# A change to a kernel

A Trainium2 kernel in Tile. Each change is traced through the code before it is run; then its result is given, and at the end why.

## The inputs

From the reference program:

~~~python
D_MODEL = 1024
BATCH = 1
SEQ = 256
DEPTH = 1
MIX_W = D_MODEL
HEAD_DIM = 64
ATTN_W = MIX_W // 2
N_ATTN_HEADS = ATTN_W // HEAD_DIM
N_KV_HEADS = 2
KV_W = N_KV_HEADS * HEAD_DIM
WINDOW = 128
BLOCK = 128
RET_W = MIX_W - ATTN_W
N_RET_HEADS = 4
RET_HEAD_DIM = RET_W // N_RET_HEADS
RET_CHUNK = 128
IN_W = ATTN_W + 2 * KV_W + 4 * RET_W
D_FF = 2816
CONV_WIDTH = 3
RMS_EPS = 1e-6
GN_EPS = 1e-6
MASK_VALUE = -1e30
CHUNK = 64
N_HEADS_A = 4
HEAD_DIM_A = 64
WIDTH_A = N_HEADS_A * 2 * HEAD_DIM_A
Q_BLOCK = 128
N_HEADS_B = 8
HEAD_DIM_B = 64
WIDTH_B = N_HEADS_B * HEAD_DIM_B
N_PREV_CHUNKS = 8
REL_CLIP = 128
IN_COLS = 3 * WIDTH_A + 3 * WIDTH_B + 2 * D_MODEL
N_EXPERTS = 32
TOP_K = 4
D_FF_2 = 1024
SWIGLU_ALPHA = 1.702
SWIGLU_LIMIT = 7.0
EXPERT_BLOCK = 128
DEEPNORM_ALPHA = (2 * DEPTH) ** 0.25
DEEPNORM_BETA = (8 * DEPTH) ** -0.25
LN_EPS = 1e-5
_drawn_inputs = setup_inputs
def setup_inputs(seed=0):
    out = dict(first_inputs(seed))
    for name, value in second_inputs(seed + 1).items():
        if name != "x":
            out[name + "_2"] = value
    return out
def setup_inputs(seed=0):
    import zlib
    import numpy as np
    out = dict(_drawn_inputs(seed))
    spreads = {}
    factors = {'mix_post_norm': 2.766,
     'ffn_pre_norm': 2.836,
     'conv_b': 5.997,
     'ffn_post_norm': 4.146,
     'b_gate_2': 8.0,
     'lambda_q1_2': 8.0,
     'lambda_k1_2': 8.0,
     'lambda_q2_2': 64.0,
     'lambda_k2_2': 52.688,
     'subln_w_2': 7.486,
     'rel_bias_2': 8.0,
     'w_branch_b_2': 2.949,
     'ln1_b_2': 2.677,
     'b_router_2': 19.418,
     'b_exp_in_2': 26.366,
     'b_exp_out_2': 8.0,
     'ln2_b_2': 2.85}
    for name, (base, spread) in spreads.items():
        noise = np.random.default_rng([zlib.crc32(name.encode()), seed]).standard_normal(out[name].shape)
        drawn = base * np.exp(spread * noise) if base else spread * noise
        out[name] = __import__('jax').numpy.asarray(drawn.astype(out[name].dtype))
    for name, factor in factors.items():
        out[name] = (out[name] * factor).astype(out[name].dtype)
    return out
~~~

## The kernel

This version passes the check below. Parts that the changes do not touch are left out, as marked.

~~~python
import math
from contextlib import ExitStack
import numpy as np
import concourse.bass as bass
import concourse.tile as tile
from concourse import mybir
F32 = mybir.dt.float32
F32R = mybir.dt.float32r
I32 = mybir.dt.int32
U32 = mybir.dt.uint32
AF = mybir.ActivationFunctionType
OP = mybir.AluOpType
AX = mybir.AxisListType
PSUM = bass.MemoryType.PSUM
D = 1024
S = 256
FF = 2816
NU = FF // 256
E = 32
K4 = 4
FIXED = 2
WIDE = (0, 1, 8, 9, 16, 17)
RING = 10
HALVES = 3
LOOK = 3
GRAIN = 2048
NATIVE_IN = (2,)
NATIVE = {128: (3,), 64: (3,)}
NPRE = 11 + 4 + 3 * NU + 20 + 4 + 4
ALPHA = 2.0 ** 0.25
LAM_INIT = 0.2
NEG = -1.0e30
C_MIXPRE, C_CONV, C_BGATE, C_SUBLN, C_LN1G, C_LN1B = 0, 8, 184, 200, 201, 209
NCOLV = 217
T_ID, T_U, T_IOTA, T_COS, T_SIN, T_DEC, T_SLIDE, T_ALIBI = 0, 128, 256, 512, 768, 1024, 2560, 2816
NTAB = 3840
class Stream:
    def __init__(self, nc, ring, halves, slots, look=1):
        self.nc, self.halves, self.slots = nc, halves, [s for s, _ in slots]
        self.plain = [n for _, n in slots]
        self.spare, self.free = ring[0], ring[1:]
        self.raw, self.loaded, self.used, self.cut = {}, 0, 0, 0
        self.held, self.parts = [], {}
        self.look, self.grain = look, 1024
    @staticmethod
    def tile(slot, dtype):
        return slot[0].tile([128, 2048], dtype, name=slot[1], tag=slot[1])
    def ahead(self, most=1000):
        while self.loaded < len(self.slots) and most and self.free:
            slot = self.free.pop(0)
            s = self.slots[self.loaded]
            t = self.tile(slot, F32)
            s = s() if callable(s) else s
            for c in range(0, 2048, 2048 if self.loaded else 1024):
                c = slice(c, c + (2048 if self.loaded else 1024))
                self.nc.sync.dma_start(t[:, c], s[:, c])
            self.raw[self.loaded] = t, slot
            self.loaded += 1
            most -= 1
    def split(self, most):
        for i in range(self.used, self.used + most):
            if i not in self.raw or i in self.parts or self.plain[i]:
                continue
            t, slot = self.raw[i]
            h = self.halves[self.cut % len(self.halves)].tile([128, 2048], F32R, name="wh")
            self.cut += 1
            l = self.tile(self.spare, F32R)
            for c in range(0, 2048, self.grain):
                c = slice(c, c + self.grain)
                self.nc.scalar.activation(h[:, c], t[:, c], AF.Copy)
                self.nc.vector.tensor_tensor(l[:, c], t[:, c], h[:, c].bitcast(F32), op=OP.subtract)
            self.parts[i], self.raw[i] = (h, l), (None, self.spare)
            self.spare = slot
    def next(self, ahead=None):
        if len(self.held) > 1:
            self.free.append(self.held.pop(0))
        self.ahead()
        self.split(1 + (self.look if ahead is None else ahead))
        t, slot = self.raw.pop(self.used)
        self.held.append(slot)
        self.used += 1
        return self.parts.pop(self.used - 1, t)
def caps(r):
    return 128 if r in WIDE else 64
def whole(c, i):
    return i - 8 in NATIVE[c] if i >= 8 else c == 64 and i % 2 == 1 and i // 2 in NATIVE_IN
def build(nc, tc, ctx, a, dbg=None):
    V, A, T, G = nc.vector, nc.scalar, nc.tensor, nc.gpsimd
    def pool(stack, name, bufs=1, **kw):
        return stack.enter_context(tc.tile_pool(name=name, bufs=bufs, **kw))
    def show(name, ap):
        if dbg is not None and name in dbg:
            nc.sync.dma_start(dbg[name], ap)
    keep = pool(ctx, "keep")
    ring = pool(ctx, "ring")
    halves = pool(ctx, "halves", HALVES)
    regs = {}
    def part(r, i):
        if r < FIXED:
            return a["wexp"][12 * r + i]
        def later():
            if r not in regs:
                regs[r] = nc.sync.value_load(ids[0:1, r:r + 1], min_val=0, max_val=E - 1)
            return a["wexp"][bass.ds(regs[r] * 12 + i, 1)].rearrange("o p c -> (o p) c")
        return later
    slots = [(a["wpre"][i], False) for i in range(NPRE)]
    slots += [(part(r, i), whole(caps(r), i)) for r in range(E) for i in range(12)]
    slots.append((a["rowv"][6:8, :].rearrange("r d -> (r d)")[None, :].to_broadcast([128, 2 * D]), True))
    ws = Stream(nc, [(ring, f"w{i}") for i in range(RING)], [halves] * HALVES, slots)
    ident = keep.tile([128, 128], F32)
    colv = keep.tile([128, NCOLV], F32)
    ones = keep.tile([128, 128], F32)
    V.memset(ones, 1.0)
    xp = ExitStack()
    xn = pool(xp, "xp", side="right").tile([128, 2, D], F32, name="xn")
    for t in range(2):
        nc.sync.dma_start(xn[:, t, :], a["x"][t * 128:(t + 1) * 128, :])
    ws.ahead(2)
    nc.scalar.dma_start(ident, a["tab"][:, T_ID:T_ID + 128])
    nc.scalar.dma_start(colv, a["colv"])
    def rsqrt(p, src, n, name):
        y = p.tile([128, n], F32, name=name)
        t = p.tile([128, n], F32, name=name + "t")
        m = p.tile([128, n], F32, name=name + "m")
        yi = y.bitcast(I32)
        V.tensor_scalar(yi, src.bitcast(I32), -0.5, float(0x5F3759DF), op0=OP.mult, op1=OP.add)
        V.tensor_scalar(m, src, -0.5, None, op0=OP.mult)
        for _ in range(3):
            if n == 1:
                V.tensor_scalar(t, y, y, m, op0=OP.mult, op1=OP.mult)
            else:
                V.tensor_tensor(t, y, y, op=OP.mult)
                V.tensor_tensor(t, t, m, op=OP.mult)
            V.scalar_tensor_tensor(y, t, 1.5, y, op0=OP.add, op1=OP.mult)
        return y
    def mean_square(p, s, junk, eps, name):
        ss = p.tile([128, 1], F32, name=name + "s")
        A.activation(junk, s, AF.Square, accum_out=ss)
        V.tensor_scalar(ss, ss, 1.0 / D, eps, op0=OP.mult, op1=OP.add)
        return rsqrt(p, ss, 1, name)
    def split(src, hi, lo):
        A.activation(hi, src, AF.Copy)
        V.tensor_tensor(lo, src, hi.bitcast(F32), op=OP.subtract)
    def split_scaled(src, scale, hi, lo):
        A.activation(hi, src, AF.Copy, scale=scale)
        V.scalar_tensor_tensor(lo, src, scale, hi.bitcast(F32), op0=OP.mult, op1=OP.subtract)
    def to_feature_major(ps, src, hi, lo, k0, nk, scale=None):
        if callable(scale):
            for k in range(k0, k0 + nk, 2):
                p = ps.tile([128, 2, 256], F32, name="b")
                for t in range(2):
                    for kk in range(2):
                        T.transpose(p[:, kk, t * 128:(t + 1) * 128], src(t, k + kk), ident)
                for kk in range(2):
                    split_scaled(p[:, kk, :], scale(k + kk), hi[:, k + kk, :], lo[:, k + kk, :])
            return
        for t in range(2):
            for k in range(k0, k0 + nk, 4):
                p = ps.tile([128, 4, 128], F32, name="b")
                for kk in range(4):
                    T.transpose(p[:, kk, :], src(t, k + kk), ident)
                h, l = (x[:, k:k + 4, t * 128:(t + 1) * 128] for x in (hi, lo))
                if scale is None:
                    split(p, h, l)
                else:
                    split_scaled(p, scale, h, l)
    def proj_t(ps, w, xh, xl, nk=8, m0=0, nm=2, cols=256):
        wh, wl = (x.rearrange("p (k c) -> p k c", k=nk) for x in w)
        p = ps.tile([128, nm, 256], F32, name="b")
        for i, (x, y) in enumerate(((wh, xh), (wl, xh), (wh, xl))):
            for m in range(nm):
                c = slice((m0 + m) * 128, (m0 + m + 1) * 128)
                for k in range(nk):
                    T.matmul(p[:, m, :], x[:, k, c], y[:, k, :], start=i == m == k == 0, stop=i == 2 and k == nk - 1,
                             skip_group_check=True)
        return p
    def proj_n(ps, w, xh, xl, c0=0, cols=256):
        wh, wl = (x.rearrange("p (k c) -> p k c", k=8) for x in w)
        p = ps.tile([128, 2, cols], F32, name="b")
        for i, (x, y) in enumerate(((xh, wh), (xl, wh), (xh, wl))):
            for t in range(2):
                r = slice(t * 128, (t + 1) * 128)
                for k in range(8):
                    T.matmul(p[:, t, :], x[:, k, r], y[:, k, c0:c0 + cols], start=i == t == k == 0,
                             stop=i == 2 and k == 7, skip_group_check=True)
        return p
    def rows_n(acc, w, xh, xl, k0, first, last):
        wh, wl = (x.rearrange("p (k c) -> p k c", k=2) for x in w)
        order = [(kk, t) for kk in range(2) for t in range(2)]
        if last:
            order.sort(key=lambda o: o[1])
        for kk, t in order:
                r = slice(t * 128, (t + 1) * 128)
                for j, (x, y) in enumerate(((xh, wh), (xh, wl), (xl, wh))):
                    for n in range(2):
                        T.matmul(acc[t][:, n, :], x[:, k0 + kk, r], y[:, kk, n * 512:(n + 1) * 512],
                                 start=first and kk == 0 and j == 0, stop=last and kk == 1 and j == 2)
    def sums(p):
        return [p.tile([128, 2, 512], F32, name=f"acc{t}") for t in range(2)]
    def bcast_row(p, r, name):
        t = p.tile([128, D], F32, name=name, bufs=1)
        nc.gpsimd.dma_start(t, a["rowv"][r:r + 1, :].to_broadcast([128, D]))
        return t
    def softmax_rows(p, s, nh, lo, n, sinks=None):
        mx = p.tile([128, nh], F32, name="mx")
        V.tensor_reduce(mx, s[:, :, lo:lo + n], axis=AX.X, op=OP.max)
        if sinks is not None:
            V.tensor_tensor(mx, mx, sinks, op=OP.max)
        nm = p.tile([128, nh], F32, name="nm")
        V.tensor_scalar(nm, mx, -1.0, None, op0=OP.mult)
        sm = p.tile([128, nh], F32, name="sm")
        for h in range(nh):
            A.activation(s[:, h, lo:lo + n], s[:, h, lo:lo + n], AF.Exp, bias=nm[:, h:h + 1],
                         accum_out=sm[:, h:h + 1])
        if sinks is not None:
            es = p.tile([128, nh], F32, name="es")
            V.tensor_tensor(es, sinks, mx, op=OP.subtract)
            A.activation(es, es, AF.Exp)
            V.tensor_tensor(sm, sm, es, op=OP.add)
        r = p.tile([128, nh], F32, name="rs")
        V.reciprocal(r, sm)
        return r
    def layer_norm(p, z, out, g, b, name):
        for t in range(2):
            st = p.tile([128, 2, 6], F32, name=name + f"st{t}")
            mv = p.tile([128, 2], F32, name=name + f"mv{t}")
            for n in range(2):
                V.bn_stats(st[:, n, :], z[t][:, n * 512:(n + 1) * 512])
            V.bn_aggr(mv, st.rearrange("p n s -> p (n s)"))
            ve = p.tile([128, 1], F32, name=name + f"ve{t}")
            V.tensor_scalar(ve, mv[:, 1:2], 1e-5, None, op0=OP.add)
            r = rsqrt(p, ve, 1, name + f"r{t}")
            V.scalar_tensor_tensor(out[:, t, :], z[t], mv[:, 0:1], g, op0=OP.subtract, op1=OP.mult)
            V.scalar_tensor_tensor(out[:, t, :], out[:, t, :], r, b, op0=OP.mult, op1=OP.add)
    def attention_pt(ps, p, pn, heads):
        pt = p.tile([128, len(heads), 384], F32, name="pt", bufs=2)
        for i, h in enumerate(heads):
            b = ps.tile([128, 384], F32, name="b")
            T.transpose(b[:, 0:128], pn[:, h, 0:128], ident)
            T.transpose(b[:, 128:256], pn[:, h, 128:256], ident)
            T.transpose(b[:, 256:384], pn[:, h, 256:384], ident)
            (A.copy if i % 2 else V.tensor_copy)(pt[:, i, :], b)
        return pt
    pre = ExitStack()
    act = pool(pre, "act", 2, side="right")
    ps = pool(pre, "ps", 4, space=PSUM)
    pacc = pool(pre, "pacc", 1, space=PSUM)
    st1 = ExitStack()
    def over_tokens(p, rs, name):
        b = ps.tile([128, 256], F32, name="b")
        for t, r in enumerate(rs):
            dg = p.tile([128, 128], F32, name="dg", bufs=2)
            V.tensor_scalar(dg, ident, r, None, op0=OP.mult)
            T.matmul(b[:, t * 128:(t + 1) * 128], ones, dg, start=True, stop=True)
        o = p.tile([128, 256], F32, name=name, bufs=1)
        A.copy(o, b)
        return o
    def over(x, n):
        return x[:, None, :].to_broadcast([128, n, 256])
    xh = act.tile([128, 8, 256], F32R, name="ah")
    xl = act.tile([128, 8, 256], F32R, name="al")
    to_feature_major(ps, lambda t, k: xn[:, t, k * 128:(k + 1) * 128], xh, xl, 0, 8,
                     lambda k: colv[:, C_MIXPRE + k:C_MIXPRE + k + 1])
    w1 = pool(st1, "w1", side="right")
    tab = w1.tile([128, 2304], F32, name="tab")
    nc.sync.dma_start(tab, a["tab"][:, T_COS:T_COS + 2304])
    cosT, sinT = tab[:, 0:256], tab[:, 256:512]
    decay = tab[:, 512:2048].rearrange("p (h c) -> p h c", h=4)
    slide = tab[:, 2048:2304]
    small = w1.tile([128, 8], F32, name="small")
    nc.sync.dma_start(small, a["small"][0:1, 0:8].to_broadcast([128, 8]))
    qa = w1.tile([128, 4, 256], F32, name="qa")
    sc = w1.tile([128, 8, 384], F32, name="sc")
    sq = sc.rearrange("p h c -> p (h c)")[:, 0:2 * D].rearrange("p (t d) -> p t d", t=2)
    for c in range(2):
        p = proj_t(ps, ws.next(), xh, xl)
        if c == 0:
            r0 = []
            for t in range(2):
                ss = w1.tile([128, 1], F32, name=f"r0{t}")
                A.activation(sq[:, t, :], xn[:, t, :], AF.Square, accum_out=ss)
                V.tensor_scalar(ss, ss, 1.0 / D, 1e-6, op0=OP.mult, op1=OP.add)
                r0.append(rsqrt(w1, ss, 1, f"r0{t}y"))
            rt = over_tokens(w1, r0, "rt")
        V.tensor_tensor(qa[:, 2 * c:2 * c + 2, :], p, over(rt, 2), op=OP.mult)
    V.tensor_tensor(tab[:, 0:512].rearrange("p (i c) -> p i c", i=2), tab[:, 0:512].rearrange("p (i c) -> p i c", i=2),
                    over(rt, 2), op=OP.mult)
    w = ws.next()
    ka = w1.tile([128, 256], F32, name="ka")
    va = w1.tile([128, 2, 128], F32, name="va")
    p = proj_t(ps, w, xh, xl, nm=1)
    V.tensor_tensor(ka, p[:, 0, :], rt, op=OP.mult)
    p = proj_n(ps, w, xh, xl, c0=128, cols=128)
    for t in range(2):
        A.activation(va[:, t, :], p[:, t, :], AF.Copy, scale=r0[t])
    def scores(q, k, tabfn, s):
        for m0 in (0, 2):
            for i in range(2):
                rr = slice(i * 64, (i + 1) * 64)
                tb = tabfn(m0, i)
                o = s[:, 2 * m0 + i:2 * m0 + i + 3:2, :]
                b = ps.tile([128, 2, 256], F32, name="b")
                for j in range(2):
                    T.matmul(b[:, j, :], q[rr, m0 + j, 128:256], k(rr, m0 + j, 256), start=True, stop=True)
                V.scalar_tensor_tensor(o[:, :, 128:384], b, 0.125, tb, op0=OP.mult, op1=OP.add)
                b = ps.tile([128, 2, 128], F32, name="b")
                for j in range(2):
                    T.matmul(b[:, j, :], q[rr, m0 + j, 0:128], k(rr, m0 + j, 128), start=True, stop=True)
                V.scalar_tensor_tensor(o[:, :, 0:128], b, 0.125, tb[:, :, 128:256], op0=OP.mult, op1=OP.add)
    scores(qa, lambda rr, m, n: ka[rr, 0:n], lambda m, i: slide[:, None, :].to_broadcast([128, 2, 256]), sc)
    rot = {}
    for nm in ("q", "k"):
        eo = []
        for i in range(2):
            p = proj_t(ps, ws.next(), xh, xl)
            eo.append(p)
        e, o = eo
        cb = cosT[:, None, :].to_broadcast([128, 2, 256])
        sb = sinT[:, None, :].to_broadcast([128, 2, 256])
        re = w1.tile([128, 2, 256], F32, name="re" + nm)
        ro = w1.tile([128, 2, 256], F32, name="ro" + nm)
        t1 = w1.tile([128, 2, 256], F32, name="t1")
        V.tensor_tensor(re, e, cb, op=OP.mult)
        V.tensor_tensor(t1, o, sb, op=OP.mult)
        V.tensor_tensor(re, re, t1, op=OP.subtract)
        V.tensor_tensor(ro, o, cb, op=OP.mult)
        t1 = w1.tile([128, 2, 256], F32, name="t1")
        V.tensor_tensor(t1, e, sb, op=OP.mult)
        V.tensor_tensor(ro, ro, t1, op=OP.add)
        rot[nm] = (re, ro)
    def attn_finish(s, nh_sinks):
        r1 = softmax_rows(w1, s, 8, 128, 256, nh_sinks)
        r0 = softmax_rows(w1, s, 8, 0, 128, nh_sinks)
        for h in range(8):
            V.tensor_scalar(s[:, h, 128:384], s[:, h, 128:384], r1[:, h:h + 1], None, op0=OP.mult)
            V.tensor_scalar(s[:, h, 0:128], s[:, h, 0:128], r0[:, h:h + 1], None, op0=OP.mult)
    attn_finish(sc, small)
    vr = w1.tile([128, 2, 512], F32, name="vr")
# ... lines 339 to 342 left out
    def values_t(pt, vfn, hi, lo, m):
        b = ps.tile([128, 256], F32, name="b")
        for i in range(2):
            h = 2 * m + i
            o = b[i * 64:(i + 1) * 64]
            T.matmul(o, vfn(h, 0), pt[:, i, 0:256], start=True, stop=False)
            T.matmul(o[:, 128:256], vfn(h, 1), pt[:, i, 256:384], start=False, stop=True)
        split(b, hi, lo)
    mh = act.tile([128, 8, 256], F32R, name="ah")
    ml = act.tile([128, 8, 256], F32R, name="al")
# ... lines 353 to 356 left out
    on = w1.tile([128, 2, 4, 128], F32, name="on")
    rst = w1.tile([128, 8, 6], F32, name="rst")
    rmv = w1.tile([128, 8, 2], F32, name="rmv")
    for h in range(4):
        rr, j = slice((h % 2) * 64, (h % 2) * 64 + 64), h // 2
        b = ps.tile([128, 384], F32, name="b")
# ... lines 363 to 366 left out
        kq = w1.tile([128, 384], F32, name="kq", bufs=2)
        V.tensor_tensor(kq, b, decay[:, h, :], op=OP.mult)
        v = vr[:, :, h * 128:(h + 1) * 128]
        b = ps.tile([128, 2, 128], F32, name="b")
# ... lines 371 to 377 left out
    rve = w1.tile([128, 8], F32, name="rve")
    V.tensor_scalar(rve, rmv[:, :, 1], 1e-6, None, op0=OP.add)
    rr8 = rsqrt(w1, rve, 8, "rr8")
    hr = w1.tile([128, 2], F32, name="hr")
# ... lines 382 to 384 left out
    gr = w1.tile([128, 2, 512], F32, name="gr")
# ... lines 386 to 390 left out
        V.scalar_tensor_tensor(th, th, 1.0, p, op0=OP.add, op1=OP.mult)
# ... lines 392 to 398 left out
    def close(stack):
        stack.close()
# ... lines 401 to 407 left out
    xw = w2.tile([128, 2, D], F32, name="xw", bufs=1)
    for t in range(2):
        V.tensor_tensor(xw[:, t, :], xn[:, t, :], rowf, op=OP.mult)
    V.tensor_tensor(rowf, row0, rowf, op=OP.mult)
    flat = [x.rearrange("p a b -> p (a b)") for x in acc]
    def norm_of(t, name):
        sq = w2.tile([128, D], F32, name="sq", bufs=1)
        return mean_square(w2, flat[t], sq, 1e-6, f"{name}{t}")
    def added(t, r, row, to, **kw):
        tmp = w2.tile([128, D], F32, name="tmp")
        V.tensor_tensor(tmp, flat[t], row, op=OP.mult)
        V.scalar_tensor_tensor(to, tmp, r, to, op0=OP.mult, op1=OP.add, **kw)
    fh = act.tile([128, 8, 256], F32R, name="ah")
    fl = act.tile([128, 8, 256], F32R, name="al")
# ... lines 422 to 426 left out
    for t in range(2):
        added(t, r1[t], row0, xn[:, t, :])
        sq = w2.tile([128, D], F32, name="sq", bufs=1)
# ... lines 430 to 433 left out
    def scaled(p):
        o = w2.tile([128, 2, 256], F32, name="up")
        V.tensor_tensor(o, p, over(rt, 2), op=OP.mult)
        return o
    def conv(p, m, tile_i, out):
        c = C_CONV + 4 * tile_i
        A.activation(out[:, m, :], p[:, m, :], AF.Identity, scale=colv[:, c + 2:c + 3], bias=colv[:, c + 3:c + 4])
        V.scalar_tensor_tensor(out[:, m, 1:], p[:, m, :255], colv[:, c + 1:c + 2], out[:, m, 1:],
                               op0=OP.mult, op1=OP.add)
        V.scalar_tensor_tensor(out[:, m, 2:], p[:, m, :254], colv[:, c:c + 1], out[:, m, 2:],
                               op0=OP.mult, op1=OP.add)
    def down(i):
        yh, yl = ys.pop(i)
        rows_n(acc, ws.next(), yh, yl, 0, i == 0, i == NU - 1)
    for i in range(NU):
# ... lines 449 to 452 left out
        cg = w2.tile([128, 2, 256], F32, name="cg")
# ... lines 454 to 457 left out
        cv = w2.tile([128, 2, 256], F32, name="cv")
        for m in range(2):
            conv(pv, m, 22 + 2 * i + m, cv)
        V.tensor_tensor(cv, cv, cg, op=OP.mult)
        yh = w2.tile([128, 2, 256], F32R, name="yh", bufs=3)
        yl = w2.tile([128, 2, 256], F32R, name="yl", bufs=3)
# ... lines 464 to 471 left out
    hh = act.tile([128, 8, 256], F32R, name="ah")
    hl = act.tile([128, 8, 256], F32R, name="al")
    xs2 = w2.tile([128, 2], F32, name="xs2")
    hg = w2.tile([128, 2, D], F32, name="xw", bufs=1)
# ... lines 476 to 480 left out
    for t in range(2):
        nmu = w2.tile([128, 1], F32, name=f"nm{t}")
        V.tensor_scalar(nmu, xs2[:, t:t + 1], -1.0 / D, None, op0=OP.mult)
        ve = w2.tile([128, 1], F32, name=f"lv{t}")
        sq = w2.tile([128, D], F32, name="sq", bufs=1)
# ... lines 486 to 496 left out
    gt = w3.tile([128, 16, 256], F32, name="gt")
    oh = act.tile([128, 8, 256], F32R, name="ah")
    ol = act.tile([128, 8, 256], F32R, name="al")
    st4 = ExitStack()
    w1 = pool(st4, "w4", side="right")
    lamt = w1.tile([128, 4, 64], F32, name="lamt")
    nc.gpsimd.dma_start(lamt.rearrange("p a b -> p (a b)"), a["small"][0:1, 8:264].to_broadcast([128, 256]))
    lp = w1.tile([128, 2, 64], F32, name="lp")
    ls = w1.tile([128, 2], F32, name="ls")
    V.tensor_tensor(lp, lamt[:, 0:4:2, :], lamt[:, 1:4:2, :], op=OP.mult)
    V.tensor_reduce(ls, lp, axis=AX.X, op=OP.add)
    A.activation(ls, ls, AF.Exp)
    nlam = w1.tile([128, 1], F32, name="nlam")
    V.tensor_tensor(nlam, ls[:, 1:2], ls[:, 0:1], op=OP.subtract)
    V.tensor_scalar(nlam, nlam, -LAM_INIT, None, op0=OP.add)
    subw = w1.tile([128, 1], F32, name="subw")
    V.tensor_scalar(subw, colv[:, C_SUBLN:C_SUBLN + 1], 1.0 - LAM_INIT, None, op0=OP.mult)
    bg = w1.tile([128, 16], F32, name="bg")
    V.tensor_scalar(bg, colv[:, C_BGATE:C_BGATE + 16], 0.5, None, op0=OP.mult)
    def qk_t(name):
        o = w1.tile([128, 4, 256], F32, name=name)
        for c in range(2):
            p = proj_t(ps, ws.next(), hh, hl)
            A.copy(o[:, 2 * c:2 * c + 2, :], p)
        return o
    def v_n(name):
        o = w1.tile([128, 2, 512], F32, name=name, bufs=2)
        for c in range(2):
            p = proj_n(ps, ws.next(), hh, hl)
            V.tensor_copy(o[:, :, c * 256:(c + 1) * 256], p)
        return o
    def gates(i):
        p = proj_t(ps, ws.next(), hh, hl)
        for m in range(2):
            A.activation(gt[:, 2 * i + m, :], p[:, m, :], AF.Tanh, scale=0.5, bias=bg[:, 2 * i + m:2 * i + m + 1])
    qA, kA, vA = qk_t("q"), qk_t("k"), v_n("v")
    sa = w1.tile([128, 8, 384], F32, name="sc")
    def alibi_tab(m, i):
        tb = w1.tile([128, 2, 256], F32, name="bias", bufs=2)
        nc.gpsimd.dma_start(tb.rearrange("p a b -> p (a b)"), a["tab"][:, T_ALIBI + m * 256:T_ALIBI + (m + 2) * 256])
        return tb
    scores(qA, lambda rr, m, n: kA[rr, m, 0:n], alibi_tab, sa)
    qB = qk_t("q")
    for c0, n in ((128, 256), (0, 128)):
        rs = softmax_rows(w1, sa, 8, c0, n)
        rl = w1.tile([128, 4], F32, name="rl")
# ... lines 543 to 549 left out
    oa = w1.tile([128, 2, 4, 128], F32, name="oa")
    ssq = w1.tile([128, 8], F32, name="ssq")
    for g in range(2):
        at = attention_pt(ps, w1, sa, (4 * g, 4 * g + 2))
        b = ps.tile([128, 2, 2, 128], F32, name="b")
# ... lines 555 to 560 left out
        for t in range(2):
            for i in range(2):
                h = 2 * g + i
                junk = w1.tile([128, 128], F32, name="junk")
                A.activation(junk, b[:, t, i, :], AF.Square, accum_out=ssq[:, t * 4 + h:t * 4 + h + 1])
    def toep_tab(m, i):
        tb = w1.tile([128, 2, 256], F32, name="bias", bufs=2)
        nc.gpsimd.dma_start(tb, a["toep"][:, 2 * m + i:2 * m + i + 3:2, :])
        V.memset(tb[0:64, :, 192:256], NEG)
        return tb
    sb_ = w1.tile([128, 8, 384], F32, name="sc")
# ... lines 572 to 592 left out
    h2h = mo.tile([128, 2, D], F32R, name="h2h")
    h2l = mo.tile([128, 2, D], F32R, name="h2l")
    iota = mo.tile([128, 256], F32, name="iota")
    nc.gpsimd.dma_start(iota, a["tab"][:, T_IOTA:T_IOTA + 256])
    fold = mo.tile([128, 64], F32, name="fold")
    nc.gpsimd.dma_start(fold, a["fold"])
    tok = mo.tile([128, 2], F32, name="tok")
    nc.gpsimd.dma_start(tok, a["tokid"])
    sortc = mo.tile([E, 2 + 3 * E], F32, name="sortc")
    nc.gpsimd.dma_start(sortc, a["sortc"])
    pg = mo.tile([128, 2, 2, E], F32, name="pg")
    gtok = mo.tile([128, 2, E, 2], F32, name="gtok")
    posm = mo.tile([128, 2, E], F32, name="posm")
    sel = mo.tile([128, 2, E], F32, name="sel")
    bexp = mo.tile([128, E, 4, 2, 2], F32, name="bexp")
    nc.gpsimd.dma_start(bexp[:, 0:FIXED].rearrange("p e f j i -> p (e f j i)"), a["bfix"])
    V.tensor_scalar(bexp[:, 0:FIXED, :, 1, :], bexp[:, 0:FIXED, :, 1, :], 1.0, None, op0=OP.add)
    ids = mo.tile([E, E], I32, name="ids")
    over = mo.tile([E, E], I32, name="over")
    most = mo.tile([E, 1], I32, name="most")
# ... lines 613 to 615 left out
    aid = mo.tile([128, 2, 128], F32R, name="aid")
# ... lines 617 to 619 left out
    wr = rp.tile([128, 8, E], F32, name="wr")
    nc.gpsimd.dma_start(wr.rearrange("p k e -> p (k e)"), a["wr"])
    br = rp.tile([128, E], F32, name="br")
    nc.gpsimd.dma_start(br, a["small"][0:1, 264:296].to_broadcast([128, E]))
    upper = rp.tile([128, 128], F32, name="upper")
    nc.gpsimd.dma_start(upper, a["tab"][:, T_U:T_U + 128])
    wrg = rp.tile([128, 8, 2, E], F32, name="wrg")
# ... lines 627 to 629 left out
    mgh = act.tile([128, 8, 256], F32R, name="ah")
    mgl = act.tile([128, 8, 256], F32R, name="al")
    for c in range(2):
        wa, wb = ws.next(), ws.next()
        for mm in range(2):
# ... lines 635 to 637 left out
            ma = w5.tile([128, 2, 256], F32, name="ma")
            mb = w5.tile([128, 2, 256], F32, name="mb")
# ... lines 640 to 649 left out
    cs = ps.tile([128, 2, E], F32, name="b")
    for k in range(8):
        T.matmul(cs.rearrange("p a e -> p (a e)"), ones, wrg[:, k].rearrange("p a e -> p (a e)"), start=k == 0, stop=k == 7)
    cr = rp.tile([128, 2, E], F32, name="cr")
    V.tensor_copy(cr, cs)
    V.tensor_tensor(cr[:, 1, :], cr[:, 1, :], br, op=OP.add)
    zs = rp.tile([128, 2], F32, name="zs")
# ... lines 657 to 659 left out
    nmu = rp.tile([128, 2], F32, name="nmu")
    lr = []
    for t in range(2):
        V.tensor_scalar(nmu[:, t:t + 1], zs[:, t:t + 1], -1.0 / D, None, op0=OP.mult)
        ve = rp.tile([128, 1], F32, name=f"ve{t}")
# ... lines 665 to 667 left out
    zt = act.tile([128, 8, 256], F32, name="ah")
    b = ps.tile([128, 2, E], F32, name="b")
    for t in range(2):
        for k0 in (0, 4):
            p = ps.tile([128, 4, 128], F32, name="b")
# ... lines 673 to 677 left out
    logits = rp.tile([128, 2, E], F32, name="logits")
# ... lines 679 to 682 left out
    v8 = rp.tile([128, 2, 8], F32, name="v8")
    i8 = rp.tile([128, 2, 8], U32, name="i8")
# ... lines 685 to 687 left out
    f4 = rp.tile([128, 2, K4], F32, name="f4")
    V.tensor_copy(f4, i8[:, :, 0:K4])
    oneh = rp.tile([128, 2, K4, E], F32, name="oneh")
# ... lines 691 to 693 left out
    b = ps.tile([128, 2, E], F32, name="b")
# ... lines 695 to 700 left out
    ex = rp.tile([128, 2, K4], F32, name="ex")
    V.tensor_tensor(ex, v8[:, :, 0:K4], v8[:, :, 0:1].to_broadcast([128, 2, K4]), op=OP.subtract)
    A.activation(ex, ex, AF.Exp)
    sm = rp.tile([128, 2], F32, name="sme")
    V.tensor_reduce(sm, ex, axis=AX.X, op=OP.add)
# ... lines 706 to 711 left out
    hn = act.tile([128, 2, D], F32, name="al")
# ... lines 713 to 723 left out
    def sort_experts():
# ... lines 725 to 727 left out
        for i, (x, y) in enumerate(((sel, ones), (ones, sel))):
            for t in range(2):
                T.matmul(b[0:E, i, :], x[:, t, :] if i == 0 else x[:, 0:E], y[:, 0:E] if i == 0 else y[:, t, :],
                         start=t == 0, stop=t == 1)
        cn = sp.tile([E, E], F32, name="cn")
        V.tensor_copy(cn, b[0:E, 0, :])
        key = sp.tile([E, 2, E], F32, name="key")
        V.tensor_scalar(key[:, 0, :], b[0:E, 0, :], float(E), sortc[:, 0:1], op0=OP.mult, op1=OP.add)
        V.scalar_tensor_tensor(key[:, 1, :], b[0:E, 1, :], float(E), sortc[:, 2:2 + E], op0=OP.mult, op1=OP.add)
        gt = sp.tile([E, E], F32, name="gt")
        V.tensor_tensor(gt, key[:, 0, :], key[:, 1, :], op=OP.is_gt)
        b = scr[1][0:E, 0:2]
        T.matmul(b, gt, ones[0:E, 0:2], start=True, stop=True)
        rank = sp.tile([E, 1], F32, name="rank")
        V.tensor_copy(rank, b[:, 0:1])
        perm = sp.tile([E, E], F32, name="perm")
        V.tensor_scalar(perm, sortc[:, 2 + 2 * E:], rank, None, op0=OP.is_equal)
        num = sp.tile([E, E], F32, name="num")
# ... lines 746 to 751 left out
        V.tensor_scalar(over, cn, 0.0, None, op0=OP.max)
        V.tensor_reduce(most, over, axis=AX.X, op=OP.max)
# ... lines 754 to 756 left out
        pgt = ep.tile([E, 4, 128], F32, name="pgt", bufs=1)
# ... lines 758 to 764 left out
        bw = [ep.tile([E, D], F32, name=n, bufs=1) for n in ("yh", "yl")]
# ... lines 766 to 771 left out
        for j in range(2):
            for i in range(2):
                V.tensor_scalar(bexp[:, FIXED:, :, j, i].rearrange("p e f -> p f e"),
                                b[:, 8 * j + i:8 * j + 8:2, FIXED:], float(j), None, op0=OP.add)
        yield
        bw = ep.tile([E, D], F32, name="yh", bufs=1)
# ... lines 778 to 782 left out
        for t in range(2):
            for i, src in ((0, h2h), (1, h2h), (0, h2l)):
                for n in range(2):
                    T.matmul(acc[t][:, n, :], aid[:, i, :], src[:, t, n * 512:(n + 1) * 512], start=False, stop=False,
                             skip_group_check=True)
    ws.free.append((pool(ctx, "ring2"), "w"))
    ws.look, ws.grain = LOOK, GRAIN
    ex2 = ExitStack()
    ws.halves = ws.halves + [pool(ex2, "halves2", 1)]
    ep = pool(ex2, "ep", 2)
    def gather(r0):
        c = caps(r0)
        dup = 128 // c
        oh = ep.tile([128, 2, 2, dup, c], F32R, name="oneh", bufs=1)
# ... lines 797 to 800 left out
        xs = [ep.tile([128, 2, 8, 128] if dup == 1 else [128, 8, 2, 64], F32R, name="xs", bufs=3) for _ in range(2)]
        for i in range(2):
            b = em.tile([128, 2], F32, name="m")
# ... lines 804 to 806 left out
            gs = ep.tile([128, 2], F32, name="gs", bufs=5)
            V.tensor_copy(gs, b)
            V.tensor_scalar(gs[:, 0:1], gs[:, 0:1], 0.5, None, op0=OP.mult)
            so = ep.tile([128, 256], F32R, name="so", bufs=4)
            V.tensor_scalar(so, iota, gs[:, 1:2], None, op0=OP.is_equal)
            slots_of[r0 + i] = xs[i], gs[:, 0:1], so
        if dup == 2:
            x4 = ep.tile([128, 2, 4, c], F32, name="x4", bufs=1)
# ... lines 815 to 817 left out
        for k in range(0, 8, 2):
            if dup == 1:
                b = em.tile([128, 2, 2, c], F32, name="m")
                for kk in range(2):
                    f = slice((k + kk) * 128, (k + kk + 1) * 128)
                    for i, (t, src) in enumerate(((0, h2h), (0, h2l), (1, h2h), (1, h2l))):
                        T.matmul(b[:, kk].rearrange("p i c -> p (i c)"), src[:, t, f],
                                 oh[:, t, :, 0, :].rearrange("p i c -> p (i c)"), start=i == 0, stop=i == 3)
                for i in range(2):
                    split(b[:, :, i, :], xs[i][:, 0, k:k + 2], xs[i][:, 1, k:k + 2])
            else:
                b = em.tile([128, 2, 2, 2, c], F32, name="m")
                for kk in range(2):
                    f = slice((k + kk) * 128, (k + kk + 1) * 128)
                    for j, src in enumerate((h2h, h2l)):
                        for t in range(2):
                            T.matmul(b[:, kk, j].rearrange("p i c -> p (i c)"), src[:, t, f], oh[:, t, :, 0, :],
                                     start=t == 0, stop=t == 1)
                for i in range(2):
# ... lines 837 to 841 left out
    def hidden(xs, c, x4=None):
        b = em.tile([128, 512], F32, name="m")
        for kh in range(2):
# ... lines 845 to 850 left out
            for i, w in enumerate((wh, wl)):
                for kk in range(4):
                    k = 4 * kh + kk
                    if c == 128:
                        T.matmul(b, xs[:, 0, k, :], w[:, kk, :], start=k == 0 and i == 0, stop=k == 7 and i == 1)
                        if i == 0:
                            T.matmul(b, xs[:, 1, k, :], w[:, kk, :], start=False, stop=False)
                    else:
                        T.matmul(b, xs[:, k].rearrange("p i c -> p (i c)"), w[:, kk, :], start=k == 0 and i == 0,
                                 stop=k == 7 and i == 1, skip_group_check=True)
        h = ep.tile([128, 512], F32, name="hs")
        A.copy(h, b)
        return h
    def gated(r, f, h, c):
        p = em.tile([128, 2, 2, c], F32, name="m")
        for j in range(4):
            if c == 128:
                T.transpose(p[:, j // 2, j % 2, :], h[:, j * 128:(j + 1) * 128], ident)
            else:
                T.matmul(p[:, j // 2, j % 2, :], h[:, j * 128:(j + 1) * 128], fold, start=True, stop=True)
        gu = ep.tile([128, 2, 2, c], F32, name="gu")
# ... lines 872 to 874 left out
        V.tensor_scalar(gs, gs, 7.0, None, op0=OP.min)
        th = ep.tile([128, 2, c], F32, name="th")
        A.activation(th, gs, AF.Tanh, scale=0.851)
        V.tensor_scalar(us, us, 8.0, -6.0, op0=OP.min, op1=OP.max)
        V.scalar_tensor_tensor(th, th, 1.0, gs, op0=OP.add, op1=OP.mult)
        if f in NATIVE[c]:
            at = ep.tile([128, 2, c], F32, name="at")
            V.tensor_tensor(at, us, th, op=OP.mult)
            return at
        V.tensor_tensor(th, us, th, op=OP.mult)
        if c == 128:
            ac = ep.tile([128, 2, 2, c], F32R, name="ea", bufs=4)
            split(th, ac[:, 0], ac[:, 1])
        else:
            ac = ep.tile([128, 2, 2, c], F32R, name="ea", bufs=4)
            split(th, ac[:, :, 0, :], ac[:, :, 1, :])
        return ac
    def out_rows(ys, j, ac, c):
        if j in NATIVE[c]:
            w = ws.next().rearrange("p (k c) -> p k c", k=2)
            parts = [(ac[:, kk, :], w[:, kk]) for kk in range(2)]
        else:
            wh, wl = (x.rearrange("p (k c) -> p k c", k=2) for x in ws.next())
            if c == 128:
                parts = [(ac[:, i, kk, :], w[:, kk]) for i, w in ((0, wh), (1, wh), (0, wl)) for kk in range(2)]
            else:
                parts = [(ac[:, kk].rearrange("p i c -> p (i c)"), w[:, kk]) for w in (wh, wl) for kk in range(2)]
        for i, (x, w) in enumerate(parts):
            for n in range(2):
                o = ys[n] if x.shape[1] == 128 else ys[n][0:64]
                T.matmul(o, x, w[:, n * 512:(n + 1) * 512], start=j == 0 and i == 0,
                         stop=j == 3 and i == len(parts) - 1, skip_group_check=True)
    def weigh(ys, gate):
        yh = ep.tile([128, 2, 512], F32R, name="yh", bufs=1)
        yl = ep.tile([128, 2, 512], F32R, name="yl", bufs=1)
        for n in range(2):
            split_scaled(ys[n], gate, yh[:, n, :], yl[:, n, :])
        return yh, yl
    def scatter(yh, yl, so, first, last):
        for t in range(2):
            for y in (yh, yl):
                for n in range(2):
                    T.matmul(acc[t][:, n, :], so[:, t * 128:(t + 1) * 128], y[:, n, :], start=first and y is yh,
                             stop=last and y is yl, skip_group_check=True)
    slots_of = {}
    for _ in gather(0):
# ... lines 921 to 923 left out
    for r in range(E):
        xs, gate, so, *x4 = slots_of.pop(r)
        c = caps(r)
        todo = gather(r + 1) if r % 2 and r + 1 < E else iter(())
        us = []
        h = hidden(xs, c)
        if r:
            scatter(*pend, r == 1, False)
        for f in range(1, 4):
            h2 = hidden(xs, c, x4[0] if x4 and f in NATIVE_IN else None)
            us.append(gated(r, f - 1, h, c))
            h = h2
# ... lines 936 to 938 left out
        ys = [em.tile([128, 512], F32, name="m") for _ in range(2)]
# ... lines 940 to 953 left out
    z = e1.tile([128, 2, D], F32, name="z")
# ... lines 955 to 957 left out
def overflow(ctx, nc, tc, ps, a, acc, h2h, h2l, iota, ident, posm, gtok, bexp, ids, over):
    V, A, T = nc.vector, nc.scalar, nc.tensor
    p = ctx.enter_context(tc.tile_pool(name="ov", bufs=1))
    num = p.tile([128, 1], F32, name="num")
    V.memset(num, -1.0)
    cap = p.tile([128, E], F32, name="cap")
    nc.sync.dma_start(cap, a["sortc"][0:1, 2 + E:2 + 2 * E].to_broadcast([128, E]))
    with tc.For_i(0, E, 1) as r:
        V.tensor_scalar(num, num, 1.0, None, op0=OP.add)
# ... lines 967 to 971 left out
def block(nc, p, ps, a, acc, h2h, h2l, iota, ident, posm, gtok, bexp, ids, num, cap, r, past):
    V, A, T = nc.vector, nc.scalar, nc.tensor
    e = nc.sync.value_load(ids[0:1, bass.ds(r, 1)], min_val=0, max_val=E - 1)
    base = p.tile([128, 1], F32, name="base")
    one = p.tile([128, E], F32, name="one")
    V.tensor_scalar(one, iota[:, 0:E], num, None, op0=OP.is_equal)
    mine = p.tile([128, 2, 3], F32, name="mine")
    pick = p.tile([128, E], F32, name="pick")
    V.tensor_tensor(pick, cap, one, op=OP.mult)
    V.tensor_reduce(base, pick, axis=AX.X, op=OP.add)
    V.tensor_scalar(base, base, float(past), None, op0=OP.add)
    oh = p.tile([128, 2, 128], F32, name="oh")
    for t in range(2):
        for i, src in enumerate((gtok[:, t, :, 0], gtok[:, t, :, 1], posm[:, t, :])):
            V.tensor_tensor(pick, src, one, op=OP.mult)
            V.tensor_reduce(mine[:, t, i:i + 1], pick, axis=AX.X, op=OP.add)
        V.tensor_tensor(mine[:, t, 2:3], mine[:, t, 2:3], base, op=OP.subtract)
        V.tensor_scalar(oh[:, t, :], iota[:, 0:128], mine[:, t, 2:3], None, op0=OP.is_equal)
    bias = p.tile([128, 16], F32, name="bias")
# ... lines 991 to 993 left out
    xs = p.tile([128, 8, 128], F32, name="xs")
    for k in range(8):
        b = ps.tile([128, 128], F32, name="m")
        c = slice(k * 128, (k + 1) * 128)
        for i, (t, src) in enumerate(((0, h2h), (0, h2l), (1, h2h), (1, h2l))):
            T.matmul(b, src[:, t, c].bitcast(F32), oh[:, t, :], start=i == 0, stop=i == 3)
        A.copy(xs[:, k, :], b)
    b = ps.tile([128, 2], F32, name="m")
    for t in range(2):
        T.matmul(b, oh[:, t, :], mine[:, t, 0:2], start=t == 0, stop=t == 1)
    gs = p.tile([128, 2], F32, name="gs")
    V.tensor_copy(gs, b)
    V.tensor_scalar(gs[:, 0:1], gs[:, 0:1], 0.5, None, op0=OP.mult)
    st = p.tile([128, S], F32, name="st")
    V.tensor_scalar(st, iota, gs[:, 1:2], gs[:, 0:1], op0=OP.is_equal, op1=OP.mult)
    at = p.tile([128, 8, 128], F32, name="at")
    us = p.tile([128, 128], F32, name="us")
    th = p.tile([128, 128], F32, name="th")
    hs = p.tile([128, 512], F32, name="hs")
    def weights(i):
        w = p.tile([128, 2048], F32, name="w", bufs=2)
        nc.sync.dma_start(w, a["wexp"][bass.ds(e * 12 + i, 1)].rearrange("o p c -> (o p) c"))
        return w
    for f in range(4):
        b = ps.tile([128, 512], F32, name="m")
# ... lines 1019 to 1024 left out
        b = ps.tile([128, 4, 128], F32, name="m")
# ... lines 1026 to 1035 left out
    y = [ps.tile([128, 512], F32, name="m") for _ in range(2)]
# ... lines 1037 to 1042 left out
    ys = p.tile([128, 2, 512], F32, name="ys")
# ... lines 1044 to 1049 left out
def _cols(w, cols):
    k = w.shape[0] // 128
    c = 2048 // k
    w = w[:, cols].reshape(k, 128, -1, c)
    return np.ascontiguousarray(w.transpose(2, 1, 0, 3)).reshape(-1, 128, 2048)
def _rows(w):
    return np.ascontiguousarray(w.reshape(-1, 2, 128, 1024).transpose(0, 2, 1, 3)).reshape(-1, 128, 2048)
def _tables():
# ... lines 1058 to 1066 left out
    tab[:, T_COS:T_COS + 256] = np.tile(np.cos(arg), (2, 1))
    tab[:, T_SIN:T_SIN + 256] = np.tile(np.sin(arg), (2, 1))
# ... lines 1069 to 1085 left out
def _sortc():
    e = np.arange(E)
    k = np.where(e < FIXED, 1000000 * (FIXED - e), E - 1 - e)
    order = [r for r in range(E) if r < FIXED or r in WIDE]
    order += [r for r in range(E) if r not in order]
    row = np.concatenate([k, [caps(r) for r in range(E)], np.argsort(order)])
    return np.concatenate([k[:, None], e[:, None], np.tile(row, (E, 1))], 1).astype(np.float32)
def _layout(i):
# ... lines 1094 to 1131 left out
    return {
        "x": i["x"][0], "wpre": wpre, "wexp": wexp, "colv": colv.T, "bin": i["b_exp_in_2"][0],
        "bfix": i["b_exp_in_2"][0][:FIXED].reshape(FIXED, 2, 4, 2, 128).transpose(4, 0, 2, 1, 3).reshape(128, -1),
        "fold": np.tile(np.eye(64, dtype=np.float32), (2, 1)), "sortc": _sortc(),
# ... lines 1136 to 1139 left out
def _program(shapes, debug=None):
    import concourse.bacc as bacc
    nc = bacc.Bacc("TRN2", target_bir_lowering=False, num_devices=1)
    a = {n: nc.dram_tensor(f"in_{n}_dram", s, F32, kind="ExternalInput").ap() for n, s in shapes.items()}
    a["out"] = nc.dram_tensor("out_0_dram", (S, D), F32, kind="ExternalOutput").ap()
    dbg = {n: nc.dram_tensor(n, s, F32, kind="ExternalOutput").ap() for n, s in (debug or {}).items()}
    with tile.TileContext(nc, schedule_with_timeline_sim=True) as tc, ExitStack() as ctx:
        build(nc, tc, ctx, a, dbg)
    return nc
def kernel(**inputs):
    from concourse.bass_utils import run_bass_kernel_spmd
    arrays = {n: np.ascontiguousarray(v) for n, v in _layout({k: np.asarray(v) for k, v in inputs.items()}).items()}
    nc = _program({n: v.shape for n, v in arrays.items()})
    r = run_bass_kernel_spmd(nc, [{f"in_{n}_dram": v for n, v in arrays.items()}], core_ids=[0])
    return r.results[0]["out_0_dram"].reshape(1, S, D)
~~~

## The check

Each version is built for the chip and then run in the instruction-level simulator with its race detector on. The run must end, and the outputs must be finite and agree with the reference within bounds. A version can fail by a data race, a semaphore race, a deadlock, NaN or inf, wrong values, a read of memory that it has not written, or a refusal by the build. The simulator fills memory that was never written with NaN and refuses most reads of bytes that still belong to an earlier tile. Tile gives a tile its slot at its first write; tiles of one tag take their slots in the order in which the code first writes them, while other ready work may be reordered; a deadlock over slots is found when the kernel is built.

## Change 1, to the kernel above

~~~diff
--- before.py
+++ after.py
@@ -23,7 +23,7 @@
 RING = 10
 HALVES = 3
 LOOK = 3
-GRAIN = 2048
+GRAIN = 1024
 NATIVE_IN = (2,)
 NATIVE = {128: (3,), 64: (3,)}
 NPRE = 11 + 4 + 3 * NU + 20 + 4 + 4
@@ -120,18 +120,7 @@
     nc.scalar.dma_start(colv, a["colv"])
     def rsqrt(p, src, n, name):
         y = p.tile([128, n], F32, name=name)
-        t = p.tile([128, n], F32, name=name + "t")
-        m = p.tile([128, n], F32, name=name + "m")
-        yi = y.bitcast(I32)
-        V.tensor_scalar(yi, src.bitcast(I32), -0.5, float(0x5F3759DF), op0=OP.mult, op1=OP.add)
-        V.tensor_scalar(m, src, -0.5, None, op0=OP.mult)
-        for _ in range(3):
-            if n == 1:
-                V.tensor_scalar(t, y, y, m, op0=OP.mult, op1=OP.mult)
-            else:
-                V.tensor_tensor(t, y, y, op=OP.mult)
-                V.tensor_tensor(t, t, m, op=OP.mult)
-            V.scalar_tensor_tensor(y, t, 1.5, y, op0=OP.add, op1=OP.mult)
+        G.tensor_scalar(y, src, 0.0, -0.5, op0=OP.add, op1=OP.pow)
         return y
     def mean_square(p, s, junk, eps, name):
         ss = p.tile([128, 1], F32, name=name + "s")
~~~

### Trace

1. The diff in order.
 - `GRAIN = 2048` becomes 1024. It reaches `ws.look, ws.grain = LOOK, GRAIN`, so it sets the column step of `Stream.split` after the expert stage begins. It touches the `wh` tiles and the spare ring slot.
 - In `rsqrt`, the tiles `name + "t"` and `name + "m"`, the view `yi` and the seed-plus-three-rounds loop on VectorE go. The tile `y` stays with the same tag and shape `[128, n]`. One `G.tensor_scalar(y, src, 0.0, -0.5, op0=OP.add, op1=OP.pow)` on GpSimd replaces them.

2. GRAIN: do the pieces cover the tile? `for c in range(0, 2048, self.grain)` with 1024 gives c = 0 and c = 1024, hence columns 0:1024 and 1024:2048. Before the change a single trip covered 0:2048. Every column of `h` and `l` is still written, with no overlap. `Stream.__init__` already sets `self.look, self.grain = look, 1024`, so all the preamble weights are split in just this way in the passing kernel. The expert weights now follow that same body. `c` is rebound inside the loop, but the next value comes from the range iterator, so the reassignment does no harm.

3. GRAIN and slots: could more pieces hold a slot across another tile's first write? Take one split. `h` is drawn from `self.halves[self.cut % len(self.halves)]` once per weight, and `l` from `self.spare` once per weight. Neither is inside the column loop. The first write of `h` is the activation at c = 0. The first write of `l` is the subtract at c = 0, which reads `t[:, 0:1024]` and `h[:, 0:1024]`. The activation at c = 1024 needs only `t`, and the subtract at c = 1024 needs `t` and `h`. The raw tile is retired after both, and its slot becomes `self.spare`. For the first expert, a middle one and the last, the order of first writes among tiles of a tag is the same as before. The sequence of slot requests is therefore unaltered, and no new hold-and-wait arises.

4. GRAIN and readers: a matmul that reads `wh[:, kk, :]` depends on whichever pieces overlap its bytes. Tile records each of those reads against the writer of the piece it overlaps. Each piece has the arithmetic it had before: an elementwise Copy to F32R and a subtract. The values are bitwise the same.

5. Operands of the new instruction. Is `src` ever in PSUM, which GpSimd cannot touch? According to the Trainium skill's page on PSUM, a GpSimd op with a PSUM operand is refused. Visible callers are these:
 - `mean_square`: `ss = p.tile([128, 1], ...)`, with p = `w2`.
 - stage one: `ss = w1.tile(...)`.
 - `layer_norm`: `ve = p.tile([128, 1], ...)`.
 - the retention norm: `rve = w1.tile([128, 8], ...)`.
 - the later `ve` tiles: `w2.tile([128, 1], ..., name=f"lv{t}")` and `rp.tile([128, 1], ..., name=f"ve{t}")`.

 Only `ps`, `pacc` and the expert PSUM pools are PSUM, and none of these tiles comes from them. The calls for the last two stand in lines left out, but the tiles prepared for them are SBUF. `y` is allocated in the same SBUF pools. Both constants are immediates, so there is no pointer scalar whose dtype or quadrant could matter. Shapes agree: `[128, 1]` to `[128, 1]`, or `[128, 8]` to `[128, 8]`.

6. Is `pow` allowed on this engine? The Trainium skill does not say which ALU operations GpSimd's tensor_scalar takes. Nothing printed settles it, so a refusal remains a residual risk. All data are fp32, so no integer rule or low-precision rule is involved.

7. Values. `y = (src + 0.0) ^ -0.5` is the reciprocal square root. The old path seeded y from the bit pattern 0x5F3759DF - bits/2. With m = -src/2, each of its rounds computed (y·y·m + 1.5)·y, and three rounds converge near fp32 precision. For src = 1 both paths give about 1, and for src = 4 both give 0.5. Can the base be zero or negative? `ss*(1/D)+eps` is at least 1e-6. `mv[:, 1:2]` is a variance plus 1e-5. `rmv[:, :, 1]` is a variance plus 1e-6. For the variances in the left-out lines, the old Newton path would also have failed on a negative input, because of its bit seed. The base is thus positive and the result finite. Router choices could flip only on last-bit differences, and both forms carry errors of about that size.

8. Ordering of the new cross-engine links. In stage one, `V.tensor_scalar(ss, ...)` writes, then GpSimd reads `ss` and writes `y`. Next `over_tokens` on VectorE reads `r` as a scalar, and later `A.activation(va..., scale=r0[t])` reads it on ScalarE. All go through tiles, so Tile places the semaphores. The skill warns that consecutive Pool instructions are no barrier between Q7 cores. Here each core reads and writes its own 16 partitions of `src` and `y`, and `src` comes from another engine with a wait. The `[128,1]` stale-scalar hazard on VectorE does not apply either, since the producer now sits on another engine with a semaphore.

9. GpSimd queue: can the new op block behind a DMA that needs a slot it would itself release? GpSimd already issues `bcast_row`, `alibi_tab`, `toep_tab` and the router tables. Take `alibi_tab`: `bias` has bufs=2, and its third DMA waits for VectorE to consume the first table in `scores`. The printed rsqrt calls of stage one and the FFN come before it in code, and the scores path asks for no rsqrt result that is produced after it. The later calls follow it. Their inputs come from VectorE and ScalarE work that does not need a later Pool DMA. Issue order follows readiness, so no cycle is visible.

10. Removed tiles: does anything outside use the `t` or `m` tags? They were local names in `rsqrt`, returned to nobody. Dropping them only frees space. No other line shown reads `r0…yt` or `rr8m`. The VectorE writes to `t` and `m` that went were consumed only by other removed writes, and the returned `y` is fully written by one instruction before any read.

11. Shared port: some VectorE ops may block a GpSimd op, and the reverse. By the skill this is an exclusive lock that delays and does not corrupt.

12. Weighing. No certain fault was found. The riskiest new access is GpSimd's read of `src` and write of `y`. It is closed by the SBUF allocations such as `ss = p.tile([128, 1], F32, name=name + "s")` and by Tile's tracking of both tiles. The remaining doubt is whether the build takes `pow` on that engine, with a small second doubt over reordering on the Pool queue. The forecast is a pass.

Verdict before the run: it passes the check (chance of passing: 80 in 100).

### Result

The version was refused by the build.

~~~text
AssertionError: tensor_scalar on nc.gpsimd: op0=add and op1=pow must each be one of bypass, add, subtract, mult, max, min, is_equal, is_gt, is_ge, is_le, is_lt, the Pool engine's TENSOR_SCALAR op set (neuron-cc: NCC_IXCG966 "Instruction engine check failed (Pool)"; a bit-vector op pair is a Vector-engine-only form there, NCC_IBIR766). not_equal and the bit-vector ops run on nc.vector.tensor_scalar; divide, pow, mod and abs_max on neither engine's tensor_scalar
  line 1141, in kernel: nc = _program({n: v.shape for n, v in arrays.items()})
  line 1136, in _program: build(nc, tc, ctx, a, dbg)
  line 272, in build: r0.append(rsqrt(w1, ss, 1, f"r0{t}y"))
  line 123, in rsqrt: G.tensor_scalar(y, src, 0.0, -0.5, op0=OP.add, op1=OP.pow)
~~~

## Trying a fix

Step 6 of the trace named this doubt: `rsqrt` asks `G.tensor_scalar` for `op1=OP.pow`. The message refuses op0=add with op1=pow at its line 123, first reached through `r0.append(rsqrt(w1, ss, 1, f"r0{t}y"))`, and allows `pow` in neither engine's `tensor_scalar`.

~~~diff
--- before.py
+++ after.py
@@ -121,5 +121,13 @@
     def rsqrt(p, src, n, name):
         y = p.tile([128, n], F32, name=name)
-        G.tensor_scalar(y, src, 0.0, -0.5, op0=OP.add, op1=OP.pow)
+        t = p.tile([128, n], F32, name=name + "t")
+        m = p.tile([128, n], F32, name=name + "m")
+        V.tensor_scalar(y.bitcast(I32), src.bitcast(I32), -0.5, float(0x5F3759DF), op0=OP.mult, op1=OP.add)
+        G.tensor_scalar(m, src, -0.5, None, op0=OP.mult)
+        for _ in range(3):
+            G.tensor_tensor(t, y, y, op=OP.mult)
+            G.tensor_tensor(t, t, m, op=OP.mult)
+            G.tensor_scalar(t, t, 1.5, None, op0=OP.add)
+            G.tensor_tensor(y, t, y, op=OP.mult)
         return y
     def mean_square(p, s, junk, eps, name):
~~~

The rounds stay on GpSimd with `mult` and `add` only, both on the allowed list, and the bit seed runs on VectorE as in the passing kernel. Thirteen GpSimd instructions per call replace one; each Q7 core keeps to its own partitions and all tiles are SBUF. The `t` and `m` tiles return to a space total that fitted before. Remaining risks are the fuller Pool queue, last-bit router differences and a fault hidden behind this refusal, with `GRAIN = 1024` kept. Chance of passing: 86 in 100.

The patched version passed the check.

The run confirms that the build accepts the `mult` and `add` forms on GpSimd and that the outputs stay within bounds; the patched version was not run on a chip. The patch cures the fault. It gives up the single instruction: the seed returns to VectorE, and the tiles `t` and `m` and the three rounds return, now on GpSimd. `GRAIN = 1024` stays.

## Why change 1 failed

The rule that decides the case comes from the message: both operations of a `tensor_scalar` on `nc.gpsimd` must belong to the Pool engine's set, and `pow` does not. The assertion fires while the instruction is being created, so slots, ordering and values are never reached. Before the change `rsqrt` ran on VectorE with `mult` and `add` as its only operations, so it never asked for a power.

On a chip. The build refuses this version, so no program exists and nothing reaches a chip.

The trace in hindsight. Step 6 asked the right question but left it as "a residual risk", and step 12 forecast a pass over it, so the legality of the operation was assumed without support. The printed code gave a warning: `rsqrt` spent a bit-pattern seed and three rounds on a reciprocal root, and no printed line of the kernel before the change uses `OP.pow` or `G.tensor_scalar`. That is a hint, not proof; the op set itself is known from the message.

Step 7 claims without a source that the power and the rounds carry errors of about the same size. The patched version computes the rounds again.

Step 5 closed the memory question by citing SBUF tiles, which holds for the printed callers, but memory legality says nothing about the operation. The reasoning on `GRAIN` in steps 2 to 4 agrees with the patched version, which keeps 1024 and passed.

To carry over. When a change moves arithmetic to GpSimd's `tensor_scalar`, check each of `op0` and `op1` against that form's op set before operands and ordering. `pow` is refused there, and per the message on VectorE's `tensor_scalar` too, while rounds built from `mult` and `add` on GpSimd passed.
